# A change to a kernel

A Trainium2 kernel in raw Bass. Each change is traced through the code before it is run; then its result is given, and at the end why.

## The inputs

From the reference program:

~~~python
D_MODEL = 2048
BATCH = 1
SEQ = 256
DEPTH = 1
CHUNK = 64
EPS = 1e-6
M_HEADS = 8
M_QK_DIM = 128
M_V_DIM = D_MODEL // M_HEADS
M_CONV = 4
M_QK = M_HEADS * M_QK_DIM
M_V = M_HEADS * M_V_DIM
A_HEADS = 32
A_KV_HEADS = 4
A_HEAD_DIM = D_MODEL // A_HEADS
A_Q = A_HEADS * A_HEAD_DIM
A_KV = A_KV_HEADS * A_HEAD_DIM
WINDOW = 128
WINDOW_CHUNKS = WINDOW // CHUNK
P_HEADS = 8
P_KEYS = 128
P_EXPERTS = P_KEYS * P_KEYS
P_TOPK = 16
P_QDIM = 256
P_HALF = P_QDIM // 2
P_TOKEN_BLOCK = 128
IN_SPLITS = (M_QK, M_QK, M_V, M_V, M_HEADS, M_HEADS, A_Q, A_KV, A_KV, D_MODEL, D_MODEL)
N_IN = M_QK * 2 + M_V * 2 + M_HEADS * 2 + A_Q + A_KV * 2 + D_MODEL * 2
kernel_name = "hybrid_mlstm_swa_sink_peer_block"
_drawn_inputs = setup_inputs
def setup_inputs(seed: int = 0) -> dict:
    key = jax.random.key(seed)
    ks = jax.random.split(key, 20)
    f32 = jnp.float32
    L = DEPTH
    def nrm(k, shape, scale):
        return jax.random.normal(k, shape, f32) * scale
    return {
        'x': jax.random.normal(ks[0], (BATCH, SEQ, D_MODEL), f32),
        'norm1_w': 1.0 + nrm(ks[1], (L, D_MODEL), 0.02),
        'w_in': nrm(ks[2], (L, D_MODEL, N_IN), D_MODEL ** -0.5),
        'conv_w': nrm(ks[3], (L, M_CONV, 2 * M_QK), M_CONV ** -0.5),
        'b_igate': nrm(ks[4], (L, M_HEADS), 0.1),
        'b_fgate': 3.0 + 3.0 * jax.random.uniform(ks[5], (L, M_HEADS), f32),
        'mlstm_norm_w': 1.0 + nrm(ks[6], (L, M_V_DIM), 0.02),
        'q_norm_w': 1.0 + nrm(ks[7], (L, A_HEAD_DIM), 0.02),
        'k_norm_w': 1.0 + nrm(ks[8], (L, A_HEAD_DIM), 0.02),
        'sinks': nrm(ks[9], (L, A_HEADS), 0.5),
        'w_proj_m': nrm(ks[10], (L, M_V, D_MODEL), M_V ** -0.5),
        'w_proj_a': nrm(ks[11], (L, A_Q, D_MODEL), A_Q ** -0.5),
        'w_out': nrm(ks[12], (L, D_MODEL, D_MODEL), D_MODEL ** -0.5),
        'norm2_w': 1.0 + nrm(ks[13], (L, D_MODEL), 0.02),
        'w_peer_q': nrm(ks[14], (L, D_MODEL, P_HEADS * P_QDIM), D_MODEL ** -0.5),
        'sub_keys': nrm(ks[15], (L, 2, P_KEYS, P_HALF), P_HALF ** -0.5),
        'expert_u': nrm(ks[16], (L, P_EXPERTS, D_MODEL), D_MODEL ** -0.5),
        'expert_v': nrm(ks[17], (L, P_EXPERTS, D_MODEL), P_HEADS ** -0.5),
    }
def setup_inputs(seed=0):
    import zlib
    import numpy as np
    out = dict(_drawn_inputs(seed))
    spreads = {}
    factors = {'b_igate': 64.0,
     'mlstm_norm_w': 10.242,
     'q_norm_w': 8.0,
     'k_norm_w': 7.537,
     'sinks': 8.0,
     'norm2_w': 8.895}
    for name, (base, spread) in spreads.items():
        noise = np.random.default_rng([zlib.crc32(name.encode()), seed]).standard_normal(out[name].shape)
        drawn = base * np.exp(spread * noise) if base else spread * noise
        out[name] = __import__('jax').numpy.asarray(drawn.astype(out[name].dtype))
    for name, factor in factors.items():
        out[name] = (out[name] * factor).astype(out[name].dtype)
    return out
~~~

## The kernel

This version passes the check below. Parts that the changes do not touch are left out, as marked.

~~~python
from contextlib import ExitStack
import numpy as np
import concourse.bass as bass
from concourse import mybir
F32 = mybir.dt.float32
R32 = mybir.dt.float32r
U32 = mybir.dt.uint32
I32 = mybir.dt.int32
ALU = mybir.AluOpType
ACT = mybir.ActivationFunctionType
AX = mybir.AxisListType
P = 128
T = 256
D = 2048
TT = T // P
KC = D // P
EPS = 1e-6
BLK = 512
UW = 1024
BU = D * BLK // P // UW
RAW, HI, LO = 4, 4, 2
MH, MV = 8, 256
AH, KVH, DH, CH = 32, 4, 64, 64
NCH = T // CH
PAIRS = AH // KVH // 2
PH, PK, TOP = 8, 128, 16
B_BIG = 12
B_GATE = 12
B_IN = 1 + B_BIG + B_GATE
B_MAT = D // BLK
B_PA, B_PM, B_WO, B_PQ = (B_IN + B_MAT * i for i in range(4))
B_END = B_PQ + B_MAT
U_U = B_END * BU
CU = P * D // P // UW
CPB = 4
U_V = U_U + PK * CU
EXP_BODY = 11
UNITS = U_V + PK * CU
C_G = 60
TPC = 4
NEG = -1.0e30
B_FIX = 1 + B_BIG
K_GATES, K_CONV, K_QK, K_ATT, K_MLSTM = 0, 0, 32, 43, 62
K_HNORM = K_MLSTM + 2 * MH + 1
K_GATED = K_HNORM + 7
K_SQ, K_KSQ = (12, 14, 18, 20), 22
K_KZERO, K_SCALE, K_KD = 27, (29, 31, 34, 35), (36, 37)
N_ITEM = KVH * NCH
def tick_of(b, k=0):
    return (b - B_FIX) * BU + k
K_HM = tick_of(B_PA)
K_X2 = tick_of(B_PQ) - 1
def block_program(nc, units, w_if, x_d, norm1, norm2, conv_w, if_bias, mnorm, qk_w, sinks, subk_d,
                  out_d, gates_d, x2_d, gel_d):
    with ExitStack() as ctx:
        def sem(name):
            return ctx.enter_context(nc.semaphore(name))
        def sb(stack, name, shape, dt=F32):
            return stack.enter_context(nc.sbuf_tensor(name, shape, dt))
        raw = sb(ctx, "raw", [P, RAW, UW])
        whi = sb(ctx, "whi", [P, HI, UW], R32)
        wlo = sb(ctx, "wlo", [P, LO, UW], R32)
        t1 = sb(ctx, "t1", [P, KC, 2, T], R32)
        t1hi, t1lo = t1[:, :, 0, :], t1[:, :, 1, :]
        ident = sb(ctx, "ident", [P, P])
        small = sb(ctx, "small", [P, 8 + TOP + 8])
        eps_t, ss, sd, rs = small[:, 0:1], small[:, 2:4], small[:, 4:6], small[:, 6:8]
        iota16 = small[:, 8:8 + TOP]
        ss_blk = small[:, 8 + TOP:].rearrange("p (a b) -> p a b", a=TT)
        with ExitStack() as p1:
            t2hi = sb(p1, "t2hi", [P, KC, T], R32)
            t2lo = sb(p1, "t2lo", [P, KC, T], R32)
            big = sb(p1, "big", [P, TT, B_BIG * BLK])
            kv = sb(p1, "kv", [P, TT, BLK])
            bt = sb(p1, "bt", [P, KC, T])
            stage = sb(p1, "stage", [P, 2, TT * BLK])
            stage4 = sb(p1, "stage4", [P, 2, TT * BLK])
            n1 = sb(p1, "n1", [P, KC])
            n2 = sb(p1, "n2", [P, KC])
            cw = sb(p1, "cw", [P, KC, 4])
            ifb = sb(p1, "ifb", [P, 16])
            mw = sb(p1, "mw", [P, KC])
            qkw = sb(p1, "qkw", [P, 2])
            sink = sb(p1, "sink", [P, KC])
            gt = sb(p1, "gt", [P, 8, TT, 16])
            qs = sb(p1, "qs", [P, 3, TT, 36])
            ast = sb(p1, "ast", [P, 2, 7, PAIRS])
            hs = sb(p1, "hs", [P, 3, TT, MH])
            hd = sb(p1, "hd", [P, 2, 2, TT])
            ones = sb(p1, "ones", [P, 2])
            mrow = sb(p1, "mrow", [MH, 3, T])
            tri = sb(p1, "tri", [P, T])
            mask = sb(p1, "mask", [P, T])
            with ExitStack() as pa:
                kte = sb(pa, "kte", [P, KVH, T])
                kto = sb(pa, "kto", [P, KVH, T])
                vb2 = sb(pa, "vb2", [P, KVH * DH])
            with ExitStack() as pm:
                wg = sb(pm, "wg", [P, KC, 16])
                wghi = sb(pm, "wghi", [P, KC, 16], R32)
                wglo = sb(pm, "wglo", [P, KC, 16], R32)
        sqj = [s[:].rearrange("p a b -> p (a b)") for s in (stage, stage4)]
        x2sq = [j[:, n * BLK:(n + 1) * BLK] for j in sqj for n in range(4)]
        qsq = stage4[:, 0, :]
        kd = stage4[:, 0, :].rearrange("p (t g r d) -> p t g r d", t=TT, g=KVH, r=2)
        hsq = stage4[:, 0, :].rearrange("p (s n) -> p s n", n=MV)
        gate_out = stage4[:, 1, :].rearrange("p (a n) -> p a n", a=TT)
# ... lines 108 to 115 left out
        def qT_of(kc):
            return big[:, kc // 8, kc % 8 * T:(kc % 8 + 1) * T]
        with ExitStack() as q0:
            qp = sb(q0, "qp", [P, TT, D])
            qT = sb(q0, "qT", [P, 2 * PH, T])
            sc = sb(q0, "sc", [P, TT, 2 * PH, PK])
            subk = sb(q0, "subk", [P, 2, PK])
            tv = sb(q0, "tv", [P, TT, 2 * PH, TOP])
            ti = sb(q0, "ti", [P, TT, 2 * PH, TOP], U32)
            tif = sb(q0, "tif", [P, TT, 2 * PH, TOP])
            cand = sb(q0, "cand", [P, TT, PH, TOP * TOP])
            bv = sb(q0, "bv", [P, TT, PH, TOP])
            bi = sb(q0, "bi", [P, TT, PH, TOP], U32)
            ba = sb(q0, "ba", [P, 2, TT, PH * TOP], U32)
            baf = sb(q0, "baf", [P, 2, TT, PH * TOP])
            eq = sb(q0, "eq", [P, TT, PH * TOP, TOP])
            hk = sb(q0, "hk", [P, 3, TT, PH * TOP])
            gsum = sb(q0, "gsum", [P, 2, TT, PH])
        g = sb(ctx, "g", [P, PK, T])
        hkT = sb(ctx, "hkT", [P, 3, T])
# ... lines 136 to 146 left out
        PS = ctx.enter_context(nc.psum_tensor("PS", [P, 8, BLK], F32))
# ... lines 148 to 193 left out
        def load_unit(sp, u, k, first=False):
            if not first:
                sp.wait_ge(lo_made, u - RAW + 1)
            sp.dma_start(raw[:, k % RAW, :], units[bass.ds(u, 1), :, :].rearrange("a p n -> p (a n)")
                         ).then_inc(raw_landed[k % RAW], 16)
        def hi_unit(act, u, k, landed):
            act.wait_ge(raw_landed[k % RAW], landed)
            if not (isinstance(u, int) and u < HI):
                act.wait_ge(unit_used, u - HI + 1)
            act.activation(whi[:, k % HI, :], raw[:, k % RAW, :], ACT.Copy).then_inc(hi_made, 1)
        def lo_unit(dve, u, k):
            dve.wait_ge(hi_made, u + 1)
            if not (isinstance(u, int) and u < LO):
                dve.wait_ge(unit_used, u - LO + 1)
            dve.tensor_tensor(wlo[:, k % LO, :], raw[:, k % RAW, :], whi[:, k % HI, :].bitcast(F32),
                              ALU.subtract).then_inc(lo_made, 1)
        def hi_fix(act, u):
            hi_unit(act, u, u, (u // RAW + 1) * 16)
        def hi_block(act, b, evacuate=None):
            for k in range(BU):
                hi_unit(act, b * BU + k, k, b * (BU // RAW * 16) + (k // RAW + 1) * 16)
                if k == HI - 1 and evacuate is not None:
                    evacuate()
        def lo_block(dve, b):
            for k in range(BU):
                lo_unit(dve, b * BU + k, k)
        def mm_block(pe, b, odd, thi, tlo, after=None, ready=None):
# ... lines 221 to 239 left out
        def turn(pe, n, kc, src):
            if n or kc >= 4:
                pe.wait_ge(t_lo, KC * n + kc - 3)
            for tt in range(TT):
                mm = pe.transpose(PS[:, 4 + kc % 4, tt * P:(tt + 1) * P], src[:, tt, kc * P:(kc + 1) * P], ident[:])
            mm.then_inc(turned, 1)
        def turn_hi(act, n, kc, thi, w):
            act.wait_ge(turned, KC * n + kc + 1)
            act.activation(thi[:, kc, :], PS[:, 4 + kc % 4, 0:T], ACT.Copy,
                           scale=(1.0 if w is None else w[:, kc:kc + 1])).then_inc(t_hi, 1)
        def turn_lo(dve, n, kc, thi, tlo, w):
            dve.wait_ge(t_hi, KC * n + kc + 1)
            dve.scalar_tensor_tensor(tlo[:, kc, :], PS[:, 4 + kc % 4, 0:T],
                                     1.0 if w is None else w[:, kc:kc + 1],
                                     thi[:, kc, :].bitcast(F32), ALU.mult, ALU.subtract).then_inc(t_lo, 1)
        def norm_root(act, m):
            act.activation(sd, ss, ACT.Sqrt, scale=1.0 / D, bias=eps_t).then_inc(n_root, 1)
        def norm_rs(dve, m):
            dve.wait_ge(n_root, m + 1)
            dve.reciprocal(rs, sd).then_inc(n_rs, 1)
            dve.wait_ge(n_rs, m + 1)
        def norm_scale(dve, xin, out, q):
            for tt in range(TT):
                dve.tensor_scalar(out[:, tt, q * BLK:(q + 1) * BLK], xin[:, tt, q * BLK:(q + 1) * BLK],
                                  rs[:, tt:tt + 1], None, ALU.mult).then_inc(n_scaled, 1)
        def norm_tiles(k):
            return range(4) if k == -1 else range(2 * k + 4, 2 * k + 6) if 0 <= k < KC // 2 - 2 else ()
        def norm_turn(pe, m, n, src, k):
            for kc in norm_tiles(k):
                pe.wait_ge(n_scaled, TT * (4 * m + kc // 4 + 1))
                turn(pe, n, kc, src)
        def norm_hi(act, n, thi, w, k):
            for kc in norm_tiles(k):
                turn_hi(act, n, kc, thi, w)
        def norm_lo(dve, n, thi, tlo, w, k):
            for kc in (norm_tiles(-1) if k == -1 else norm_tiles(k - 1) if k > 0 else ()):
                turn_lo(dve, n, kc, thi, tlo, w)
        def window(c):
            return {0: [(0, 0, CH)], 1: [(0, 0, P)], 2: [(0, P, P + CH), (CH, CH, P)], 3: [(0, CH * 2, T)]}[c]
        def keys_of(c):
            return CH if c == 0 else P
        def y_tile(t):
            b, k = B_FIX + t // BU, t % BU
            return 4 * (b - B_PM - 1) + k - 1 if B_PM < b <= B_WO and 1 <= k <= 4 else None
        def mden(b):
            return PS[:, 5, 3 * P + TT * b:3 * P + TT * (b + 1)]
# ... lines 286 to 294 left out
            def store_gelu(c, k):
                sp.wait_ge(gelu_done, c + 1)
                sp.dma_start(gel_d[bass.ds(c, 1), :, :].rearrange("a p t -> p (a t)"), gel[:, k % 2, :]
                             ).then_inc(gel_stored[k % 2], 16)
            def load_gelu(c, k):
                if isinstance(c, int) and c < CPB + 2:
                    sp.wait_ge(gel_stored[k % 2], (c // 2 + 1) * 16)
                if isinstance(c, int) and c < 2:
                    sp.wait_ge(g_mm, T)
                else:
                    sp.wait_ge(w_made, c - 1)
                sp.dma_start(gback[:, k % 2, :], gel_d[bass.ds(c, 1), :, :].rearrange("a p t -> p (a t)")
                             ).then_inc(gel_back[k % 2], 16)
            def u_body(i, first, last=False):
                for k in range(CPB):
                    for j in range(CU):
                        n = CU * k + j
                        load_unit(sp, i * (CPB * CU) + (U_U + n), n)
                    if last and k == CPB - 2:
                        load_gelu(0, 0)
                        load_gelu(1, 1)
                    if not first:
                        store_gelu(i * CPB - CPB + k, k)
# ... lines 318 to 321 left out
            def v_body(i, first, last):
                for k in range(CPB):
                    if not (first or last and k >= CPB - 2):
                        load_gelu(i * CPB + (k + 2), k)
                    for j in range(CU):
                        n = CU * k + j
                        load_unit(sp, i * (CPB * CU) + (U_V + n), n)
                    if first:
                        load_gelu(i * CPB + (k + 2), k)
                        store_gelu(PK - CPB + k, k)
# ... lines 332 to 344 left out
        def _(pool):
# ... lines 346 to 353 left out
            pool.memset(mask[:], 0.0).then_inc(consts, 1)
            pool.iota(iota16, pattern=[[1, TOP]], base=0, channel_multiplier=0,
                      allow_small_or_imprecise_dtypes=True).then_inc(iota_set, 1)
            pool.wait_ge(consts, 4)
# ... lines 358 to 363 left out
            def gates_away(first, last):
                for n in range(first, last):
                    for tt in range(TT):
                        if tt == 0:
                            pool.wait_ge(gate_sb, n + 1)
                        else:
                            pool.wait_ge(block_out, B_FIX + n + 1)
                        pool.dma_start(gates_d[n, :, tt * BLK:(tt + 1) * BLK], gate_out[:, tt, :]
                                       ).then_inc(gate_stored[tt], 16)
            def gates_back(dst, first, s):
                for st in gate_stored:
                    pool.wait_ge(st, 16 * (first + B_MAT))
                for n in range(B_MAT):
                    pool.dma_start(dst[:, :, n * BLK:(n + 1) * BLK],
                                   gates_d[first + n].rearrange("p (a n) -> p a n", a=TT)).then_inc(s, 16)
# ... lines 379 to 400 left out
        def _(act):
# ... lines 402 to 418 left out
            def out_kv():
                act.activation(kv[:], PS[:, 0:TT, :], ACT.Copy).then_inc(block_out, 1)
            def out_big(b, odd):
                act.activation(big[:, :, bass.ds((b - 1) * BLK, BLK)], PS[:, 2 * odd:2 * odd + TT, :], ACT.Copy
                               ).then_inc(block_out, 1)
            def out_gate(b):
                n = b - B_FIX
                for tt in range(TT):
                    if n:
                        act.wait_ge(gate_stored[tt], 16 * n)
                    act.activation(gate_out[:, tt, :], PS[:, 2 * (b % 2) + tt, :], ACT.Sigmoid
                                   ).then_inc(gate_sb if tt == 0 else block_out, 1)
# ... lines 431 to 546 left out
            def qT_copy(n):
                act.wait_ge(qp_turned, n + 1)
                act.activation(qT[:, n, :], PS[:, 4 + n % 4, 0:T], ACT.Copy).then_inc(qT_sb, 1)
            def score_copy(n):
                act.wait_ge(score_mm, n + 1)
                act.activation(sc[:, :, 2 * n:2 * n + 2, :].rearrange("p a c k -> p c a k"),
                               PS[:, 4 + n % 4, :].rearrange("p (c a k) -> p c a k", c=2, a=TT), ACT.Copy
                               ).then_inc(score_sb, 1)
            def gelu_chunk(c, k):
                act.wait_ge(a_summed, c + 1)
                act.activation(gel[:, k % 2, :], gel[:, k % 2, :], ACT.Gelu).then_inc(gelu_done, 1)
            def g_copy(c, k):
                act.wait_ge(g_mm, c * TPC - (C_G - 1) * TPC)
                act.activation(g[:, :, bass.ds(c * TPC - C_G * TPC, TPC)].rearrange("p k t -> p t k"),
                               PS[:, 4 + k % 4, :].rearrange("p (t k) -> p t k", t=TPC), ACT.Copy).then_inc(g_out, 1)
            def u_hi(i, n):
                hi_unit(act, i * (CPB * CU) + (U_U + n), n,
                        i * (CPB * CU // RAW * 16) + (U_U // RAW + n // RAW + 1) * 16)
            def u_body(i, first=False, build=(False, False)):
                for k in range(CPB):
                    for j in range(CU):
                        u_hi(i, CU * k + j)
                    if not first or k >= 2:
                        gelu_chunk(i * CPB + (k - 2), k - 2 + CPB)
                    if build[0] if k >= 2 else build[1]:
                        g_copy(i * CPB + (k - 2), k - 2 + CPB)
            n_unit = CPB * CU
            for n in range(2 * n_unit):
# ... lines 575 to 581 left out
                if n >= 3 + n_unit:
                    score_copy(n - 3 - n_unit)
            for n in range(PH - 3, PH):
                u_hi(2, n - (PH - 3))
                score_copy(n)
            u_hi(2, 3)
            gelu_chunk(2 * CPB - 2, CPB - 2)
            gelu_chunk(2 * CPB - 1, CPB - 1)
            for k in range(2, CPB):
                for j in range(CU):
                    u_hi(2, CU * k + j)
                gelu_chunk(2 * CPB + k - 2, k - 2)
            with act.Fori(3, EXP_BODY) as i:
                u_body(i)
            act.wait_ge(best_sub, 1)
            act.activation(bv[:], bv[:], ACT.Exp).then_inc(best_exp, 1)
            with act.Fori(EXP_BODY, C_G // CPB) as i:
                u_body(i)
            u_body(C_G // CPB, build=(True, False))
# ... lines 601 to 604 left out
            def w_hi(c, k):
                act.wait_ge(w_made, c + 1)
                if isinstance(c, int) and c < CPB:
                    act.wait_ge(unit_used, U_V)
                else:
                    act.wait_ge(unit_used, c * CU + (U_V - CU * (CPB - 1)))
                act.activation(t1hi[:, k % CPB, :], g[:, bass.ds(c, 1), :].rearrange("p a t -> p (a t)"), ACT.Copy
                               ).then_inc(wch_hi, 1)
            def v_body(i, last=False, made=0):
                for k in range(CPB):
                    for j in range(CU):
                        n = CU * k + j
                        if n < made:
                            continue
                        hi_unit(act, i * (CPB * CU) + (U_V + n), n,
                                i * (CPB * CU // RAW * 16) + (U_V // RAW + n // RAW + 1) * 16)
                    if not (last and k == CPB - 1):
                        w_hi(i * CPB + (k + 1), k + 1)
# ... lines 623 to 633 left out
        def _(pe):
# ... lines 635 to 642 left out
            def tick(t):
# ... lines 644 to 705 left out
                if 3 <= s < N_ITEM + 3:
# ... lines 707 to 709 left out
                    if i >= 1:
                        pe.wait_ge(av_lo, i)
                    cols = slice(T + gq * DH, T + (gq + 1) * DH)
                    v = (kv[:, 0, cols], kv[:, 0, cols], vb2[:, gq * DH:(gq + 1) * DH], kv[:, 1, cols])[c]
                    for par in range(2):
# ... lines 715 to 717 left out
                if 0 <= s < N_ITEM:
# ... lines 719 to 721 left out
                    for j in range(PAIRS):
                        qj = qT_of(PAIRS * gq + j)[:, c * CH:(c + 1) * CH]
                        for par, kt in ((0, kte), (1, kto)):
                            for at, k0, k1 in window(c):
                                mm = pe.matmul(PS[par * CH:(par + 1) * CH, 4 + b, j * P + at:j * P + at + k1 - k0],
                                               qj, kt[:, gq, k0:k1], start=True, stop=True)
                    mm.then_inc(logits_s, 1)
# ... lines 729 to 741 left out
                if s % 2 == 0 and 0 <= h < MH:
                    if h >= 1:
                        pe.wait_ge(ms_p, h)
                        pe.wait_ge(mn_step, 4 * h - 3)
                    pe.matmul(PS[:, 4, 0:T], ident[0:MH, h:h + 1].to_broadcast([MH, P]), mfin,
                              start=True, stop=True)
                    pe.matmul(PS[:, 5, 0:T], bt[:, MH + h, 0:P], bt[:, h, :], start=True, stop=True)
                    pe.matmul(PS[:, 5, T:3 * P], bt[:, MH + h, P:T], bt[:, h, P:T], start=True, stop=True
                              ).then_inc(ms_mm, 1)
                if s % 2 == 1 and 0 <= h < MH:
# ... lines 752 to 754 left out
                    v = [R1[:, tt, h * MV:(h + 1) * MV] for tt in range(TT)]
                    for rhs, at in ((v, [PS[:, 6 + b, tt * MV:(tt + 1) * MV] for tt in range(TT)]),
                                    ([ones[:, 0:1]] * TT, [mden(b)[:, tt:tt + 1] for tt in range(TT)])):
                        pe.matmul(at[0], pp[:, b, 0:P], rhs[0], start=True, stop=True)
                        pe.matmul(at[1], pp[:, b, P:T], rhs[0], start=True, stop=False)
                        mm = pe.matmul(at[1], pp[:, b, T:3 * P], rhs[1], start=False, stop=True)
                    mm.then_inc(mn_mm, 1)
                if 0 <= t - K_HM < KC:
# ... lines 763 to 776 left out
            def turn_query(n):
                if n == 0:
                    pe.wait_ge(block_out, B_END)
                if n >= 4:
                    pe.wait_ge(qT_sb, n - 3)
                for tt in range(TT):
                    mm = pe.transpose(PS[:, 4 + n % 4, tt * P:(tt + 1) * P], qp[:, tt, n * P:(n + 1) * P], ident[:])
                mm.then_inc(qp_turned, 1)
            def scores(n):
                if n == 0:
                    pe.wait_ge(subk_in, 16)
                pe.wait_ge(qT_sb, 2 * PH)
                if n >= 4:
                    pe.wait_ge(score_sb, n - 3)
                for c in range(2):
                    for tt in range(TT):
                        at = (c * TT + tt) * PK
                        mm = pe.matmul(PS[:, 4 + n % 4, at:at + PK], qT[:, 2 * n + c, tt * P:(tt + 1) * P],
                                       subk[:, c, :], start=True, stop=True)
                mm.then_inc(score_mm, 1)
            def g_token(i, k, m):
                t = i * (CPB * TPC) + (k * TPC + m - C_G * TPC)
                pe.wait_ge(onehots, t + 1)
                pe.matmul(PS[:, 4 + k, m * PK:(m + 1) * PK], oha[:, m % 2, :], ohb[:, m % 2, :],
                          start=True, stop=True).then_inc(g_mm, 1)
# ... lines 802 to 808 left out
                    def hi_pass(stop):
                        return pe.matmul(PS[:, (k + 2) % 4, :], wh, t1[:, kc].rearrange("p s t -> p (s t)"),
                                         start=(kc == 0), stop=stop)
                    def lo_pass():
                        return pe.matmul(PS[:, (k + 2) % 4, 0:T], wl, t1hi[:, kc, :], start=False, stop=False)
# ... lines 814 to 860 left out
            def v_body(i, first, last):
                for k in range(CPB):
                    pe.wait_ge(wch_lo, i * CPB + (k + 1))
                    for j in range(CU):
                        n = CU * k + j
                        pe.wait_ge(lo_made, i * (CPB * CU) + (U_V + n + 1))
                        for tt in range(TT):
                            sh, sl = t1hi[:, k, tt * P:(tt + 1) * P], t1lo[:, k, tt * P:(tt + 1) * P]
                            for half in range(2):
                                o = PS[:, 4 * tt + 2 * j + half, :]
                                vh = whi[:, n % HI, half * BLK:(half + 1) * BLK]
                                vl = v_lo[n % len(v_lo)][:, half * BLK:(half + 1) * BLK]
                                pe.matmul(o, sh, vh, start=(first and k == 0), stop=False)
                                pe.matmul(o, sh, vl, start=False, stop=False)
# ... lines 875 to 881 left out
        def _(dve):
# ... lines 883 to 901 left out
            def cols(b):
                n = (b - B_IN) % B_MAT
                return slice(n * BLK, (n + 1) * BLK)
            def out_block(b):
                dve.wait_ge(unit_used, (b + 1) * BU)
# ... lines 907 to 911 left out
                elif b < B_WO:
# ... lines 913 to 915 left out
                    dve.wait_ge(block_out, b + 1)
                    dve.tensor_tensor(R0[:, :, cols(b)], R0[:, :, cols(b)], R1[:, :, cols(b)], ALU.add
                                      ).then_inc(y_add, 1)
                elif b < B_PQ:
                    if b == B_WO:
                        dve.wait_ge(xr_in, 16)
                    dve.tensor_tensor(R2[:, :, cols(b)], banks, R2[:, :, cols(b)], ALU.add).then_inc(block_out, 1)
                else:
                    dve.tensor_copy(qp[:, :, cols(b)], banks).then_inc(block_out, 1)
            def tick(t):
# ... lines 926 to 928 left out
                if t == K_GATES + 5:
                    dve.wait_ge(if_turned, 1)
                    dve.tensor_tensor(pre, PS[:, 6, 0:TT * 16].rearrange("p (a n) -> p a n", a=TT),
                                      ifb[:].unsqueeze(1).to_broadcast([P, TT, 16]), ALU.add).then_inc(if_sb, 1)
                    dve.wait_ge(if_sb, 1)
                    dve.tensor_scalar(fmin, pre, 0.0, None, ALU.min).then_inc(f_min, 1)
# ... lines 935 to 956 left out
                if t == K_GATES + 13:
                    dve.wait_ge(mt_mm, 1)
                    dve.tensor_tensor(mt, PS[:, 7, 0:TT * MH].rearrange("p (a n) -> p a n", a=TT), bsum, ALU.add
                                      ).then_inc(mt_s, 1)
                for at, backs in ((1, (1,)), (2, (2, 3))):
                    n = t - K_CONV - at
                    if n % 2 or not 0 <= n // 2 < KC:
                        continue
                    n //= 2
                    x, y = PS[:, 4 + n % 2, 0:T], bt[:, n, :]
                    for back in backs:
# ... lines 968 to 971 left out
                        dve.scalar_tensor_tensor(y[:, back:T], x[:, 0:T - back], cw[:, n, 3 - back:4 - back],
                                                 y[:, back:T], ALU.mult, ALU.add
                                                 ).then_inc(conv_step if back < 3 else conv_done, 1)
                n = t - K_CONV - 9
# ... lines 976 to 980 left out
                if t - 1 in K_SQ:
                    m = K_SQ.index(t - 1)
                    dve.wait_ge(q_sq, m + 1)
                    dve.tensor_reduce(qs[:, 0, m // 2, m % 2 * 16:(m % 2 + 1) * 16],
                                      qsq.rearrange("p (h d) -> p h d", d=DH), AX.X, ALU.add).then_inc(q_sum, 1)
                if t == K_KSQ + 1:
                    dve.wait_ge(q_sq, 2 * TT + 1)
                    dve.tensor_reduce(qs[:, 0, :, AH:AH + KVH], ksq.rearrange("p a (h d) -> p a h d", d=DH), AX.X,
                                      ALU.add).then_inc(q_sum, 1)
                if t == K_KZERO:
                    dve.wait_ge(q_sum, 2 * TT + 1)
# ... lines 992 to 998 left out
                if t in K_SCALE:
                    half, tt = divmod(K_SCALE.index(t), TT)
                    q = R2[:, tt, half * UW:(half + 1) * UW].rearrange("p (h d) -> p h d", d=DH)
                    dve.tensor_tensor(q, q, qs[:, 2, tt, half * 16:(half + 1) * 16].unsqueeze(2)
                                      .to_broadcast([P, 16, DH]), ALU.mult).then_inc(q_scaled, 1)
                if t in K_KD:
                    tt = K_KD.index(t)
                    for r in range(2):
                        dve.tensor_tensor(kd[:, tt, :, r, :], kv[:, tt, 0:T].rearrange("p (h d) -> p h d", d=DH),
                                          qs[:, 2, tt, AH:AH + KVH].unsqueeze(2).to_broadcast([P, KVH, DH]), ALU.mult
                                          ).then_inc(q_scaled, 1)
                for n in range(2 * (t - K_QK - 1), 2 * (t - K_QK - 1) + 2):
# ... lines 1011 to 1027 left out
                if 1 <= s <= N_ITEM:
                    i, b, w = s - 1, (s - 1) % 2, keys_of((s - 1) % NCH)
                    dve.wait_ge(prob_exp, i + 1)
                    if w < P:
                        dve.memset(prob[:, b, :, w:P], 0.0)
                    dve.tensor_tensor(ast[:, b, 5, :], ast[:, b, 3, :], ast[:, b, 4, :], ALU.add).then_inc(st_sum, 1)
                    dve.wait_ge(st_sum, i + 1)
                    dve.reciprocal(ast[:, b, 6, :], ast[:, b, 5, :]).then_inc(st_rec, 1)
                    dve.wait_ge(st_rec, i + 1)
                    dve.tensor_tensor(prob[:, b, :, 0:w], prob[:, b, :, 0:w],
                                      ast[:, b, 6, :].unsqueeze(2).to_broadcast([P, PAIRS, w]), ALU.mult
                                      ).then_inc(prob_norm, 1)
                if 3 <= s < N_ITEM + 3:
                    i = s - 3
                    gq, c = i // NCH, i % NCH
                    dve.wait_ge(av_hi, i + 1)
                    at = (slice(None), slice(PAIRS * gq, PAIRS * (gq + 1)), slice(c * CH, (c + 1) * CH))
                    dve.tensor_tensor(t2lo[at], PS[:, 7, 0:T].rearrange("p (j l) -> p j l", j=PAIRS),
                                      t2hi[at].bitcast(F32), ALU.subtract).then_inc(av_lo, 1)
                if 0 <= s < N_ITEM:
                    b, gq, w = s % 2, s // NCH, keys_of(s % NCH)
# ... lines 1049 to 1060 left out
                    if h == 0:
                        dve.wait_ge(expnm_s, 1)
                    dve.wait_ge(mn_mm, h + 1)
                    den = hd[:, b, 0, :]
                    dve.tensor_copy(den, mden(b)).then_inc(mn_step, 1)
                    dve.wait_ge(mn_step, 4 * h + 1)
                    dve.scalar_tensor_tensor(den, den, -1.0, den, ALU.mult, ALU.max).then_inc(mn_step, 1)
                    dve.wait_ge(mn_step, 4 * h + 2)
                    dve.tensor_tensor(den, den, expnm[:, :, h], ALU.max).then_inc(mn_step, 1)
                    dve.wait_ge(mn_step, 4 * h + 3)
                    dve.reciprocal(hd[:, b, 1, :], den).then_inc(mn_step, 1)
                    dve.wait_ge(mn_step, 4 * h + 4)
                    for tt in range(TT):
                        mm = dve.tensor_scalar(R2[:, tt, h * MV:(h + 1) * MV], PS[:, 6 + b, tt * MV:(tt + 1) * MV],
                                               hd[:, b, 1, tt:tt + 1], None, ALU.mult)
                    mm.then_inc(h_out, 1)
                h, b = s // 2, s // 2 % 2
                if s % 2 == 0 and 0 <= h < MH:
                    dve.wait_ge(ms_mm, h + 1)
                    if h >= 2:
                        dve.wait_ge(ms_p, h - 1)
                    dve.scalar_tensor_tensor(ee[:, b, 0:T], PS[:, 4, 0:T], -1.0, mask[:], ALU.mult,
                                             ALU.add)
                    dve.scalar_tensor_tensor(ee[:, b, T:3 * P], PS[:, 4, P:T], -1.0, mask[:, 0:P],
                                             ALU.mult, ALU.add).then_inc(ms_arg, 1)
                if s % 2 == 1 and 0 <= h < MH:
                    dve.wait_ge(ms_exp, h + 1)
                    if h >= 2:
                        dve.wait_ge(mn_mm, h - 1)
                    dve.scalar_tensor_tensor(pp[:, b, :], PS[:, 5, 0:3 * P], float(P) ** -0.5, ee[:, b, :],
                                             ALU.mult, ALU.mult).then_inc(ms_p, 1)
                if t == K_HNORM + 1:
                    dve.wait_ge(h_root, 1)
                    dve.reciprocal(hs[:, 2], hs[:, 1]).then_inc(h_rs, 1)
                m = t - K_GATED
                if 0 <= m < 2 * TT:
                    if m == 0:
                        dve.wait_ge(h_rs, 1)
                        dve.wait_ge(o_in, 16 * B_MAT)
                    tt = m // 2
                    for h in range(m % 2 * MH // 2, (m % 2 + 1) * MH // 2):
                        at = slice(h * MV, (h + 1) * MV)
                        mm = dve.scalar_tensor_tensor(R2[:, tt, at], R2[:, tt, at], hs[:, 2, tt, h:h + 1],
                                                      o_sb[:, tt, at], ALU.mult, ALU.mult)
                    mm.then_inc(h_gated, 1)
                if 0 <= t - K_HM - 1 < KC:
                    turn_lo(dve, 1, t - K_HM - 1, t1hi, t1lo, mw)
                if y_tile(t - 1) is not None:
                    turn_lo(dve, 2, y_tile(t - 1), t2hi, t2lo, None)
                if t == K_X2:
                    out_block(B_PQ - 1)
                    dve.wait_ge(n_sq, TT + TT * B_MAT)
                    dve.tensor_reduce(ss, ss_blk, AX.X, ALU.add).then_inc(x2_sum, 1)
                    norm_rs(dve, 1)
                    norm_scale(dve, R2, R0, 0)
                    norm_scale(dve, R2, R0, 1)
                if t >= K_X2:
                    norm_lo(dve, 3, t1hi, t1lo, n2, t - K_X2 - 1)
                if 0 <= t - K_X2 < 2:
                    norm_scale(dve, R2, R0, 2 + t - K_X2)
            for u in range(B_FIX * BU, B_END * BU):
                lo_unit(dve, u, u)
                if u > B_FIX * BU:
                    tick(u - B_FIX * BU - 1)
            out_block(B_END - 1)
            done = [0]
            def step(ins):
                done[0] += 1
                ins.then_inc(route, 1)
                dve.wait_ge(route, done[0])
            def top16(rows):
                for v, tv_, _ in rows:
                    ins = dve.max(tv_[:, 0:8], v)
                step(ins)
                yield
                for v, tv_, ti_ in rows:
                    ins = dve.max_index(ti_[:, 0:8], tv_[:, 0:8], v)
                step(ins)
                yield
                for v, tv_, _ in rows:
                    ins = dve.match_replace(v, tv_[:, 0:8], v, NEG)
                step(ins)
                yield
                for v, tv_, _ in rows:
                    ins = dve.max(tv_[:, 8:16], v)
                step(ins)
                yield
                for v, tv_, ti_ in rows:
                    ins = dve.max_index(ti_[:, 8:16], tv_[:, 8:16], v)
                step(ins)
                yield
            def routing():
                for n in range(PH):
                    dve.wait_ge(score_sb, n + 1)
                    yield from top16([(sc[:, tt, 2 * n + c, :], tv[:, tt, 2 * n + c, :], ti[:, tt, 2 * n + c, :])
                                      for tt in range(TT) for c in range(2)])
                step(dve.tensor_copy(tif[:], ti[:]))
                yield
                for tt in range(TT):
                    v = tv[:, tt, :, :].rearrange("p (h c) k -> p h c k", c=2)
                    step(dve.tensor_tensor(cand[:, tt].rearrange("p h (a b) -> p h a b", a=TOP),
                                           v[:, :, 0, :].unsqueeze(3).to_broadcast([P, PH, TOP, TOP]),
                                           v[:, :, 1, :].unsqueeze(2).to_broadcast([P, PH, TOP, TOP]), ALU.add))
                    yield
                for tt in range(TT):
                    for h0 in range(0, PH, 4):
                        yield from top16([(cand[:, tt, h, :], bv[:, tt, h, :], bi[:, tt, h, :])
                                          for h in range(h0, h0 + 4)])
                step(dve.tensor_copy(gsum[:, 0], bv[:, :, :, 0]))
                dve.tensor_tensor(bv[:], bv[:], gsum[:, 0].unsqueeze(3).to_broadcast([P, TT, PH, TOP]), ALU.subtract
                                  ).then_inc(best_sub, 1)
                yield
                flat = bi[:].rearrange("p a h k -> p a (h k)")
                dve.tensor_scalar(ba[:, 0], flat, 4, None, ALU.logical_shift_right)
                step(dve.tensor_scalar(ba[:, 1], flat, TOP - 1, None, ALU.bitwise_and))
                step(dve.tensor_copy(baf[:], ba[:]))
                yield
                half = PH * TOP // 2
                parts = [(tt, slice(m * half, (m + 1) * half), slice(m * PH // 2, (m + 1) * PH // 2))
                         for tt in range(TT) for m in range(2)]
                for c in range(2):
                    for tt, hks, _ in parts:
                        step(dve.tensor_tensor(eq[:, tt, hks], baf[:, c, tt, hks].unsqueeze(2)
                                               .to_broadcast([P, half, TOP]),
                                               iota16.unsqueeze(1).to_broadcast([P, half, TOP]), ALU.is_equal))
                        yield
                    for tt, hks, hh in parts:
                        e = eq[:, tt, hks].rearrange("p (h k) a -> p h k a", k=TOP)
                        side = tif[:, tt].rearrange("p (h c) k -> p h c k", c=2)[:, hh, c, :]
                        step(dve.tensor_tensor(e, e, side.unsqueeze(2).to_broadcast([P, PH // 2, TOP, TOP]), ALU.mult))
                        yield
                    for tt, hks, _ in parts:
                        step(dve.tensor_reduce(hk[:, c, tt, hks], eq[:, tt, hks], AX.X, ALU.add))
                        yield
                dve.wait_ge(best_exp, 1)
                step(dve.tensor_reduce(gsum[:, 0], bv[:], AX.X, ALU.add))
                step(dve.reciprocal(gsum[:, 1], gsum[:, 0]))
                dve.tensor_tensor(hk[:, 2].rearrange("p a (h k) -> p a h k", h=PH), bv[:],
                                  gsum[:, 1].unsqueeze(3).to_broadcast([P, TT, PH, TOP]), ALU.mult
                                  ).then_inc(hk_ready, 1)
                yield
            def a_sum(c, k):
                if not (isinstance(c, int) and c < 2):
                    dve.wait_ge(gel_stored[k % 2], (c // 2) * 16 if isinstance(c, int) else c * 8 - (k % 2) * 8)
                halves = PS[:, (k + 2) % 4, :].rearrange("p (s t) -> p t s", s=2)
                dve.tensor_reduce(gel[:, k % 2, :], halves, AX.X, ALU.add).then_inc(a_summed, 1)
            def u_lo(u):
                lo_unit(dve, U_U + u, u)
                if u % CU == CU - 1 and u > CU:
                    a_sum(u // CU - 1, u // CU - 1)
            dve.wait_ge(iota_set, 1)
            steps = routing()
            first_step = 2 * CPB * CU + 2
            for u in range(C_G * CU - CU):
                u_lo(u)
                if u >= first_step:
                    next(steps, None)
            assert next(steps, "over") == "over"
            for n in range(3):
                if n < CU:
                    u_lo(C_G * CU - CU + n)
                dve.wait_ge(hk_turned, n + 1)
                dve.tensor_copy(hkT[:, n, :], PS[:, 4 + n, 0:T]).then_inc(hkT_sb, 1)
            dve.wait_ge(hkT_sb, 3)
            dve.wait_ge(iota_set, 2)
            def onehot(t, k, first=False):
                if not first:
                    dve.wait_ge(g_mm, t - 1)
                at = bass.ds(t, 1)
                dve.tensor_scalar(oha[:, k, :], iota[:], hkT[:, 0, at], hkT[:, 2, at], ALU.is_equal, ALU.mult)
                dve.tensor_scalar(ohb[:, k, :], iota[:], hkT[:, 1, at], None, ALU.is_equal).then_inc(onehots, 1)
            def onehot_body(i, first=False):
                for n in range(CPB * CU):
                    lo_unit(dve, i * (CPB * CU) + (U_U + C_G * CU + n), n)
                    if n % CU == CU - 1:
                        a_sum(i * CPB + (C_G + n // CU - 1), (n // CU - 1) % CPB)
                    for k in range(2):
                        onehot(i * (CPB * CU * 2) + (2 * n + k), k, first and n == 0)
# ... lines 1239 to 1241 left out
            def w_chunk(c, k, back):
                dve.wait_ge(gel_back[k % 2], back)
                gc = g[:, bass.ds(c, 1), :].rearrange("p a t -> p (a t)")
                dve.tensor_tensor(gc, gback[:, k % 2, :], gc, ALU.mult).then_inc(w_made, 1)
            def w_lo(c, k):
                dve.wait_ge(wch_hi, c + 1)
                dve.tensor_tensor(t1lo[:, k % CPB, :], g[:, bass.ds(c, 1), :].rearrange("p a t -> p (a t)"),
                                  t1hi[:, k % CPB, :].bitcast(F32), ALU.subtract).then_inc(wch_lo, 1)
            def v_lo_unit(i, n):
                u = i * (CPB * CU) + (U_V + n)
                dve.wait_ge(hi_made, u + 1)
                if isinstance(u, int) and u < U_V + LO:
                    dve.wait_ge(unit_used, u - LO + 1)
                elif isinstance(u, int) and u < U_V + len(v_lo):
                    dve.wait_ge(unit_used, U_V)
                else:
                    dve.wait_ge(unit_used, u - len(v_lo) + 1)
                dve.tensor_tensor(v_lo[n % len(v_lo)], raw[:, n % RAW, :], whi[:, n % HI, :].bitcast(F32),
                                  ALU.subtract).then_inc(lo_made, 1)
            def v_body(i, last=False, made=0):
                for k in range(CPB):
                    for j in range(CU):
                        if CU * k + j >= made:
                            v_lo_unit(i, CU * k + j)
                        if j == 0 and not (last and k >= CPB - 2):
                            w_chunk(i * CPB + (k + 2), k, i * 32 + (k // 2 + 2) * 16)
                        if j == 1 and not (last and k == CPB - 1):
                            w_lo(i * CPB + (k + 1), k + 1)
# ... lines 1270 to 1284 left out
            for j in range(CU):
                dve.wait_ge(unit_used, UNITS - CU + 1 + j)
                for tt in range(TT):
                    dve.tensor_tensor(out_sb[tt][:, j * UW:(j + 1) * UW],
                                      PS[:, 4 * tt + 2 * j:4 * tt + 2 * j + 2, :].rearrange("p b n -> p (b n)"),
                                      x2_back[tt][:, j * UW:(j + 1) * UW], ALU.add).then_inc(y_out, 1)
def lay_out(inputs):
    a = {k: np.asarray(v) for k, v in inputs.items()}
    w = a["w_in"][0]
    cut = np.cumsum([0, 1024, 1024, 2048, 2048, 8, 8, 2048, 256, 256, 2048, 2048])
    qm, km, vm, om, im, fm, qa, ka, va, gm, ga = (w[:, cut[i]:cut[i + 1]] for i in range(11))
    def blocks(m):
        n = m.shape[1] // BLK
        return m.reshape(BU, 2, P, n, BLK).transpose(3, 0, 2, 1, 4).reshape(n * BU, P, UW)
# ... lines 1299 to 1303 left out
    def column(x):
        return np.ascontiguousarray(x.reshape(KC, P).T)
    def rep(x, n):
        return np.ascontiguousarray(np.broadcast_to(x, (n,) + x.shape))
# ... lines 1308 to 1310 left out
    qk = np.stack([np.tile(a["q_norm_w"][0], 2), np.tile(a["k_norm_w"][0], 2)], axis=1)
    return {
# ... lines 1313 to 1319 left out
        "mnorm": column(np.tile(a["mlstm_norm_w"][0], MH)),
# ... lines 1321 to 1324 left out
def ka_va(ka, va):
    return np.concatenate([ka, va], axis=1)
def kernel(**inputs):
    import concourse.bacc as _bacc
    from concourse.bass_utils import run_bass_kernel_spmd as _run
    nc = _bacc.Bacc("TRN2", target_bir_lowering=False, num_devices=1)
    arrays, args = {}, []
    for name, v in lay_out(inputs).items():
        v = np.ascontiguousarray(v)
        arrays[f"in_{name}"] = v
        args.append(nc.dram_tensor(f"in_{name}", v.shape, F32, kind="ExternalInput").ap())
    out = nc.dram_tensor("out", (P, TT, D), F32, kind="ExternalOutput").ap()
    gates = nc.dram_tensor("gates_spill", (B_GATE, P, TT * BLK), F32, kind="Internal").ap()
    x2 = nc.dram_tensor("x2_spill", (P, TT, D), F32, kind="Internal").ap()
    gel = nc.dram_tensor("gelu_spill", (PK, P, T), F32, kind="Internal").ap()
# ... lines 1340 to 1343 left out
~~~

## The check

Each version is built for the chip and then run in the instruction-level simulator with its race detector on. The run must end, and the outputs must be finite and agree with the reference within bounds. A version can fail by a data race, a semaphore race, a deadlock, NaN or inf, wrong values, a read of memory that it has not written, or a refusal by the build. The simulator fills memory that was never written with NaN and refuses most reads of bytes that still belong to an earlier tile.

## Change 1, to the kernel above

~~~diff
--- before.py
+++ after.py
@@ -34,7 +34,7 @@
 CU = P * D // P // UW
 CPB = 4
 U_V = U_U + PK * CU
-EXP_BODY = 11
+EXP_BODY = 12
 UNITS = U_V + PK * CU
 C_G = 60
 TPC = 4
@@ -1128,15 +1128,20 @@
                 done[0] += 1
                 ins.then_inc(route, 1)
                 dve.wait_ge(route, done[0])
-            def top16(rows):
+            def top16(rows, finer=False):
+                def positions(at):
+                    for n, (v, tv_, ti_) in enumerate(rows):
+                        ins = dve.max_index(ti_[:, at:at + 8], tv_[:, at:at + 8], v)
+                        if finer and n == len(rows) // 2 - 1:
+                            step(ins)
+                            yield
+                    step(ins)
+                    yield
                 for v, tv_, _ in rows:
                     ins = dve.max(tv_[:, 0:8], v)
                 step(ins)
                 yield
-                for v, tv_, ti_ in rows:
-                    ins = dve.max_index(ti_[:, 0:8], tv_[:, 0:8], v)
-                step(ins)
-                yield
+                yield from positions(0)
                 for v, tv_, _ in rows:
                     ins = dve.match_replace(v, tv_[:, 0:8], v, NEG)
                 step(ins)
@@ -1145,10 +1150,7 @@
                     ins = dve.max(tv_[:, 8:16], v)
                 step(ins)
                 yield
-                for v, tv_, ti_ in rows:
-                    ins = dve.max_index(ti_[:, 8:16], tv_[:, 8:16], v)
-                step(ins)
-                yield
+                yield from positions(8)
             def routing():
                 for n in range(PH):
                     dve.wait_ge(score_sb, n + 1)
@@ -1157,15 +1159,17 @@
                 step(dve.tensor_copy(tif[:], ti[:]))
                 yield
                 for tt in range(TT):
-                    v = tv[:, tt, :, :].rearrange("p (h c) k -> p h c k", c=2)
-                    step(dve.tensor_tensor(cand[:, tt].rearrange("p h (a b) -> p h a b", a=TOP),
-                                           v[:, :, 0, :].unsqueeze(3).to_broadcast([P, PH, TOP, TOP]),
-                                           v[:, :, 1, :].unsqueeze(2).to_broadcast([P, PH, TOP, TOP]), ALU.add))
-                    yield
+                    for hh in (slice(0, PH // 2), slice(PH // 2, PH)):
+                        v = tv[:, tt, :, :].rearrange("p (h c) k -> p h c k", c=2)[:, hh]
+                        step(dve.tensor_tensor(cand[:, tt, hh].rearrange("p h (a b) -> p h a b", a=TOP),
+                                               v[:, :, 0, :].unsqueeze(3).to_broadcast([P, PH // 2, TOP, TOP]),
+                                               v[:, :, 1, :].unsqueeze(2).to_broadcast([P, PH // 2, TOP, TOP]),
+                                               ALU.add))
+                        yield
                 for tt in range(TT):
                     for h0 in range(0, PH, 4):
                         yield from top16([(cand[:, tt, h, :], bv[:, tt, h, :], bi[:, tt, h, :])
-                                          for h in range(h0, h0 + 4)])
+                                          for h in range(h0, h0 + 4)], finer=True)
                 step(dve.tensor_copy(gsum[:, 0], bv[:, :, :, 0]))
                 dve.tensor_tensor(bv[:], bv[:], gsum[:, 0].unsqueeze(3).to_broadcast([P, TT, PH, TOP]), ALU.subtract
                                   ).then_inc(best_sub, 1)
~~~

### Trace

1. Hunks in order.
 - `EXP_BODY` goes from 11 to 12. It sets the ScalarE point that waits on `best_sub`, runs Exp on `bv` and raises `best_exp`.
 - `top16` gains `finer` and an inner generator `positions`. It touches `ti_`, `tv_`, `v` and the semaphore `route`.
 - Both `max_index` loops become `yield from positions(0)` and `yield from positions(8)`.
 - The `cand` add is split into head halves `hh`, and touches `cand` and `tv`.
 - The second family of `top16` calls passes `finer=True`, on `cand`, `bv` and `bi`.

2. Constants. `CU = 128*2048//128//1024 = 2`, `CPB = 4`, `C_G = 60`, so `C_G // CPB` is 15. `first_step = 2*CPB*CU + 2 = 18`. The VectorE loop `for u in range(C_G * CU - CU)` runs u = 0..117 and calls `next(steps, None)` for u = 18..117, which is 100 calls. One further call must return "over".

3. Does the longer generator still finish in 100 calls?
 - The score part gives 8 calls of `top16` with 5 yields each, 40 in all. With `finer` false, `positions` yields once, as the old loops did.
 - `tif` gives 1, so 41. The `cand` halves give 2*2 = 4, so 45 (before: 43).
 - Each finer call yields max 1, positions 2, replace 1, max 1, positions 2, hence 7. Four calls give 28, so 73 (before: 63).
 - `best_sub` gives 1 (74) and `baf` 1 (75). The two sides give 2*(4+4+4) = 24 (99), and the last yield makes 100.
 - Call 100 falls at u = 117 and returns at the last yield. The asserted `next` then runs off the end and returns "over". The count fits exactly, with no slack.

4. `finer` with four rows: `len(rows) // 2 - 1` is 1. At n = 1 the second `max_index` gets `step(ins)` and a yield; rows 2 and 3 follow, and the trailing `step(ins)` is on row 3. No instruction receives two increments. `done[0]` rises once per step, as does `route`, and both are used by this one generator on this one engine, so each wait names exactly the last increment.

5. Same-engine hazards around the split. The Trainium skill's VectorE page says a following VectorE instruction may read stale data where no semaphore is waited on.
 - `max_index` reads `tv_[:, at:at+8]`, written by the `max` group, whose last instruction carries a `step`. ScalarE, VectorE and GpSimdE queues are strict FIFO by the PSUM page, and the increment is attached to the engine instruction itself, the last of the group.
 - `match_replace` overwrites `v` after both halves have been stepped. The second half still reads the unreplaced `v`, since replacement comes after `yield from positions(0)` returns.
 - Between the halves the caller inserts `u_lo`, which touches `raw`, `whi`, `wlo`, `PS` and `gel`, none of them a routing operand in the printed code. The match-value pair belongs to one `max_index` call, so a yield cannot fall inside it.

6. The `cand` halves. `tv[:, tt, :, :].rearrange(...)` has shape [128, 8, 2, 16], and `[:, hh]` makes it [128, 4, 2, 16]. `v[:, :, 0, :]` is [128, 4, 16]; `unsqueeze(3)` and `unsqueeze(2)` broadcast to [128, 4, 16, 16]. `cand[:, tt, hh]` is [128, 4, 256], viewed as [128, 4, 16, 16]. Shapes agree, and dimension count and start partition are unchanged. `slice(0, 4)` and `slice(4, 8)` for both `tt` write all of `cand`, each with a `step`, before the first `top16` on it. The inputs `tv` were stepped in the score part, so no unwritten byte is read.

7. Does the moved `best_sub` fit the ScalarE order? It is raised in call 74, at u = 18 + 73 = 91, after `u_lo(91)`, which waits on `hi_made` for unit 91.
 - ScalarE now runs `act.Fori(3, EXP_BODY)` for i = 3..11 and so makes hi units up to 11*8+7 = 95 before `act.wait_ge(best_sub, 1)`. Unit 91 is among them.
 - With 11 it would have stopped after unit 87 and blocked VectorE. The constant moves with the count.

8. Other waits on the way to that point. Body 11 ends in `gelu_chunk(45)`, which waits `a_summed` for 46 sums.
 - `u_lo(u)` sums chunk u//2 − 1 at odd u, so chunk 45 is summed at u = 93. VectorE gets there from 91 without needing `best_exp`.
 - `u_lo(92)` and `u_lo(93)` need hi 92 and 93, made at k = 2 before `gelu_chunk(44)`. That chunk's sum is at u = 91, ahead of the step.
 - `a_sum(45)` waits for chunk 43's store. Its gelu comes at k = 1 of body 11 and needs the sum made at u = 89.
 There is no cycle: ScalarE reaches the wait after u = 93, and the increment from u = 91 is already due.

9. After the wait, `act.activation(bv[:], bv[:], ACT.Exp)` runs, and then `act.Fori(12, 15)` makes units 96..119. VectorE takes `dve.wait_ge(best_exp, 1)` only in call 100, u = 117, long after ScalarE has passed that Exp to make unit 117. Between calls 75 and 99 VectorE touches `bi`, `ba`, `baf`, `eq`, `tif` and `hk`, not `bv`. The subtract carrying `best_sub` is the last VectorE access to `bv` before ScalarE's. `gsum[:, 0]` is rewritten only after many stepped instructions. No open access remains.

10. `hk_ready` now rises at u = 117 instead of u = 107. Could TensorE wait for it too early? Its wait lies in lines left out (814 to 860). Printed code shows the consumer side: `u_lo(118)` and then `dve.wait_ge(hk_turned, 1)`, after an assertion that allows routing to run through u = 117. A wait placed before units 112..117 would block, but no printed line shows one; this point stays open.

11. Buffers behind routing. `g` is allocated after `q0` closes, so it may share bytes with the routing tiles. `g_copy` waits on `g_mm`, whose matmuls wait on `onehots`, issued after `dve.wait_ge(hkT_sb, 3)` and hence after all routing calls. Later steps do not move past that chain. Tiles in lines 136 to 146 are not visible.

12. Weighing. The printed code shows no fault: yields equal calls at 100, the split `max_index` groups are stepped, and the shapes match. The riskiest access is ScalarE's in-place Exp on `bv`, closed by `act.wait_ge(best_sub, 1)` together with `EXP_BODY = 12`, which supplies unit 91 beforehand. The residual risk is TensorE's unseen wait for `hk_ready`, which would show as a deadlock. The forecast is that the version will pass.

Verdict before the run: it passes the check (chance of passing: 89 in 100).

### Result

The version passed the check.

## Why change 1 passed

A near version deadlocked:

~~~text
DeadlockException: Deadlock detected!
simulate(): machine quiescent with 39 timeline(s) still parked — deadlock:
  core 0 I-10829: parked on SemWait { wait: SyncWait { sync_type: semaphore, id: 104, ant_name: Some("hi_made"), wait_mode: sem_ge_imm, wait_value: Some(417), wait_reg: None }, receive_overhead_ns: 11 }
  core 0 I-11809: parked on SemWait { wait: SyncWait { sync_type: semaphore, id: 105, ant_name: Some("lo_made"), wait_mode: sem_ge_reg, wait_value: None, wait_reg: Some("SP_tmp_139") }, receive_overhead_ns: 0 }
[cut]
~~~

From that version to this one:

~~~diff
--- before.py
+++ after.py
@@ -35,5 +35,5 @@
 CPB = 4
 U_V = U_U + PK * CU
-EXP_BODY = 11
+EXP_BODY = 12
 UNITS = U_V + PK * CU
 C_G = 60
~~~

The risk is the split routing arriving later than the ScalarE wait for it. Recounted, `routing()` now yields 100 times, at u = 18..117. The `best_sub` increment is call 74, at u = 91; before the change it was call 64, at u = 81. VectorE reaches it only after `u_lo(91)`, whose `dve.wait_ge(hi_made, u + 1)` needs ScalarE to have made that unit.

`EXP_BODY = 12` keeps this right. `act.Fori(3, EXP_BODY)` then makes units through 11*8+7 = 95 before `act.wait_ge(best_sub, 1)`. The old value, 11, ends at unit 87, which sufficed for u = 81.

The near version kept 11, and its message shows the result. `U_U` = 41*8 = 328, and `hi_made` at 417 means absolute unit 416, relative unit 88, the first that ScalarE never makes. I-10829 is likely VectorE's `lo_unit`, though the message does not name the engine. The park on `lo_made` through `SP_tmp_139` is likely the load queue behind it. The deciding rule comes from the code: units made before a wait must cover every unit the awaited increment depends on. In the version before the change, 11 already met it.

The other exact fit is `range(C_G * CU - CU)`: 100 calls for 100 yields, then "over" for the assertion.

On a chip. No chip run of this version is shown, and a pass in the simulator leaves that open.

The trace in hindsight. The forecast was right. Step 7 decided it: `best_sub` at u = 91, units made through 95, and a stop after 87 with the old constant, just what the near version's message shows. Steps 3 and 8 recount correctly.

Step 10 is false in one range: "A wait placed before units 112..117 would block". `lo_unit` at u = 117 needs `unit_used` only up to relative unit 115, so a wait before 116 or 117 would not block through it; 112..115 would.

Steps 10 and 11 rested on left-out lines. The pass settles in the simulator that TensorE's `hk_ready` wait does not deadlock and that no unseen buffer overlap races.

To carry over. When a generator interleaved with a unit loop gains yields, recount the unit at which each of its semaphore increments falls, and check that the engine waiting on it has by then produced every unit the loop needs to get there.
